# A change to a kernel

A Trainium2 kernel in Tile. Each change is traced through the code before it is run; then its result is given, and at the end why.

## The inputs

From the reference program:

~~~python
D_MODEL = 1024
BATCH = 1
SEQ = 512
DEPTH = 2
N_META = 16
CHUNK = 128
PAD_FRONT = (-N_META) % CHUNK
RET_HEADS = 4
RET_QK_DIM = D_MODEL // 8
RET_V_DIM = 2 * RET_QK_DIM
RET_QK_W = RET_HEADS * RET_QK_DIM
RET_V_W = RET_HEADS * RET_V_DIM
CONV_CH = D_MODEL
CONV_WIDTH = 31
MIX_IN_EVEN = 2 * RET_QK_W + 2 * RET_V_W + 2 * CONV_CH
MIX_OUT_EVEN = RET_V_W + CONV_CH
RET_DECAY_OFFSET = 5.0
ROPE_BASE = 10000.0
SB_HEADS = 16
SB_HEAD_DIM = D_MODEL // SB_HEADS
D_FF = 4 * D_MODEL
EPS = 1e-6
N_EVEN = (DEPTH + 1) // 2
N_ODD = DEPTH // 2
kernel_name = "hybrid_retention_conformer_stickbreaking_trunk"
_first_inputs = setup_inputs
_drawn_inputs = setup_inputs
def setup_inputs(seed: int = 0) -> dict:
    key = jax.random.key(seed)
    ks = jax.random.split(key, 17)
    nrm = lambda kk, shape, s: jax.random.normal(kk, shape, jnp.float32) * s
    return {
        "x": nrm(ks[0], (BATCH, SEQ, D_MODEL), 1.0),
        "meta": nrm(ks[1], (N_META, D_MODEL), 1.0),
        "norm_mix_g": 1.0 + nrm(ks[2], (DEPTH, D_MODEL), 0.02),
        "norm_mlp_g": 1.0 + nrm(ks[3], (DEPTH, D_MODEL), 0.02),
        "even_w_in": nrm(ks[4], (N_EVEN, D_MODEL, MIX_IN_EVEN), D_MODEL ** -0.5),
        "even_ret_gn_g": 1.0 + nrm(ks[5], (N_EVEN, RET_HEADS, RET_V_DIM), 0.02),
        "even_conv_w": nrm(ks[6], (N_EVEN, CONV_WIDTH, CONV_CH), CONV_WIDTH ** -0.5),
        "even_conv_b": nrm(ks[7], (N_EVEN, CONV_CH), 0.01),
        "even_conv_ln_g": 1.0 + nrm(ks[8], (N_EVEN, CONV_CH), 0.02),
        "even_conv_ln_b": nrm(ks[9], (N_EVEN, CONV_CH), 0.01),
        "even_w_out": nrm(ks[10], (N_EVEN, MIX_OUT_EVEN, D_MODEL), MIX_OUT_EVEN ** -0.5),
        "odd_w_qkv": nrm(ks[11], (N_ODD, D_MODEL, 3 * D_MODEL), D_MODEL ** -0.5),
        "odd_q_norm_g": 1.0 + nrm(ks[12], (N_ODD, SB_HEAD_DIM), 0.02),
        "odd_k_norm_g": 1.0 + nrm(ks[13], (N_ODD, SB_HEAD_DIM), 0.02),
        "odd_w_o": nrm(ks[14], (N_ODD, D_MODEL, D_MODEL), D_MODEL ** -0.5),
        "mlp_w1": nrm(ks[15], (DEPTH, D_MODEL, D_FF), D_MODEL ** -0.5),
        "mlp_w2": nrm(ks[16], (DEPTH, D_FF, D_MODEL), D_FF ** -0.5),
    }
def setup_inputs(seed=0):
    import zlib
    import numpy as np
    out = dict(_first_inputs(seed))
    spreads = {}
    factors = {'norm_mlp_g': 2.674,
     'even_ret_gn_g': 6.556,
     'even_conv_b': 6.871,
     'even_conv_ln_g': 5.792,
     'even_conv_ln_b': 8.0,
     'odd_q_norm_g': 8.0,
     'odd_k_norm_g': 8.0}
    for name, (base, spread) in spreads.items():
        noise = np.random.default_rng([zlib.crc32(name.encode()), seed]).standard_normal(out[name].shape)
        drawn = base * np.exp(spread * noise) if base else spread * noise
        out[name] = __import__('jax').numpy.asarray(drawn.astype(out[name].dtype))
    for name, factor in factors.items():
        out[name] = (out[name] * factor).astype(out[name].dtype)
    return out
def setup_inputs(seed=0):
    import zlib
    import numpy as np
    out = dict(_drawn_inputs(seed))
    spreads = {}
    factors = {'even_ret_gn_g': 32.522,
     'even_conv_ln_g': 33.714,
     'even_conv_ln_b': 47.635,
     'odd_q_norm_g': 200.0,
     'odd_k_norm_g': 200.0,
     'norm_mlp_g': 2.932,
     'odd_w_qkv': 4.457,
     'odd_w_o': 4.507}
    for name, (base, spread) in spreads.items():
        noise = np.random.default_rng([zlib.crc32(name.encode()), seed]).standard_normal(out[name].shape)
        drawn = base * np.exp(spread * noise) if base else spread * noise
        out[name] = __import__('jax').numpy.asarray(drawn.astype(out[name].dtype))
    for name, factor in factors.items():
        out[name] = (out[name] * factor).astype(out[name].dtype)
    return out
~~~

## The kernel

This version passes the check below. Parts that the changes do not touch are left out, as marked.

~~~python
import math
from contextlib import ExitStack
import numpy as np
import concourse.bass as bass
import concourse.tile as tile
from concourse import mybir
from concourse._compat import with_exitstack
F32 = mybir.dt.float32
F32R = mybir.dt.float32r
BF16 = mybir.dt.bfloat16
AF = mybir.ActivationFunctionType
ALU = mybir.AluOpType
PSUM = bass.MemoryType.PSUM
P = 128
SEQ = 512
NMETA = 16
T = SEQ + NMETA
HT = T // 2
D = 1024
NK = D // P
DFF = 4 * D
TAPS = 31
TAS = [2,3,3,4,4,5,5,5]
TAP = .68
WAIT = (2, 2, 2, 1)
LW = (3,3)
CAP = 2
SD = 5
UP = 48
WARM, LAG, RK = 10, 2, 1
ZS, TS, VS = (0, 2, 4, 6), (9, 10, 11, 13), (15, 17)
KW, AW, VW = (3, 3), 11, 2
ES, MS = (24, 29), 22
ATT = {}
for a_ in range(2):
    for q_ in range(4):
        ATT.setdefault(12 * a_ + ZS[q_], []).append(("Z", a_, q_))
        ATT.setdefault(12 * a_ + TS[q_], []).append(("T", a_, 3 - q_))
    for i_, kb_ in enumerate(((3, 2), (1, 0))):
        ATT.setdefault(12 * a_ + VS[i_], []).append(("V", a_, kb_))
    ATT.setdefault(ES[a_], []).append(("E", a_))
ATT.setdefault(MS, []).append(("M",))
EPS = 1e-6
RH = 4
SBH = 16
PC_NORM = 0
PC_QN = PC_NORM + 4 * NK
PC_KN = PC_QN + 1
PC_CONVW = PC_KN + 1
PC_CONVB = PC_CONVW + NK * TAPS
PC_LNG = PC_CONVB + NK
PC_LNB = PC_LNG + NK
PC_GN = PC_LNB + NK
NPC = PC_GN + NK
CC_ID = 0
CC_ONE = CC_ID + P
CC_BLK = CC_ONE + P
CC_CAUS = CC_BLK + P
CC_COS = CC_CAUS + P
CC_SIN = CC_COS + T
CC_MASK = CC_SIN + T
CC_KDEC = CC_MASK + RH * P
CC_S = CC_KDEC + RH
CC_S2 = CC_S + RH
NCC = CC_S2 + RH
RET_LOGG = [math.log1p(-(2.0 ** (-5.0 - h))) for h in range(RH)]
RET_GC = [math.exp(P * lg) for lg in RET_LOGG]
DBG = None
KA = 6
# ... lines 70 to 88 left out
MLP_STEPS = [(1, 0), (1, 1), (2, 0), (1, 2), (2, 1), (1, 3), (2, 2), (2, 3)]
def mlp_units(layer):
    units = []
    for which, c in MLP_STEPS:
        for m in range(NK):
            if which == 1:
                units.append((f"w1_{layer}", 0, c * D + m * P))
            else:
                units.append((f"w2_{layer}", c * D, m * P))
    return units
@with_exitstack
def trunk(ctx, tc, xT, wts, par, con, out):
    nc = tc.nc
    pool = lambda name, **kw: ctx.enter_context(tc.tile_pool(name=name, **kw))
    cp = pool("const", bufs=1)
    wp = pool("wts", bufs=2)
    sp = pool("small", bufs=2)
    act = pool("act", bufs=1)
    def psums():
        st = ExitStack()
        return (st, st.enter_context(tc.tile_pool(name="pmm", bufs=2, space=PSUM, reuse_waits="tile")),
                st.enter_context(tc.tile_pool(name="pax", bufs=4, space=PSUM, reuse_waits="tile")))
    psum, pmm, pax = psums()
    pt = cp.tile([P, PC_CONVW], F32, name="pt")
    ca = cp.tile([P, CC_COS], F32, name="ca")
    ident = ca[:, CC_ID:CC_ID + P]
    ones = ca[:, CC_ONE:CC_ONE + P]
    col = lambda c: pt[:, c:c + 1]
    mcol = lambda c: ptm[:, c - PC_CONVW:c - PC_CONVW + 1]
    h = [act.tile([P, T], F32, name=f"h{m}") for m in range(NK)]
# ... lines 119 to 121 left out
    def load(n=1):
        u = len(raws)
        raws.append(wp.tile([P, NK, P], F32, tag="raw", name=f"raw{u}", bufs=2))
        for i in range(n):
            ks = slice(i * NK // n, (i + 1) * NK // n)
            nc.sync.dma_start(raws[u][:, ks], wts[u, :, ks])
    def prepare(n=1):
        u = state["unit"]
        if u == len(order):
            return
        state["unit"] = u + 1
        if u == len(raws):
            load()
        raw = raws[u]
        hi = wp.tile([P, NK, P], F32R, tag="whi", name=f"whi{u}", bufs=3)
        lo = wp.tile([P, NK, P], F32R, tag="wlo", name=f"wlo{u}", bufs=3)
        att = order[u][0] in ("w_qkv", "w_oa")
        copy = nc.vector.tensor_copy if att or u == 0 else nc.scalar.copy
        eng = nc.gpsimd if 3 <= u < UP or att else nc.vector
        if eng is nc.vector:
            between.spent(1.1)
        ready.append((order[u][0], hi, lo))
        def part(i):
            ks = slice(i * NK // n, (i + 1) * NK // n)
            copy(hi[:, ks], raw[:, ks])
            eng.tensor_tensor(lo[:, ks], raw[:, ks], hi[:, ks].bitcast(F32), ALU.subtract)
        part(0)
        return lambda: [part(i) for i in range(1, n)]
    def weights(what, ahead=True):
        name, hi, lo = ready.pop(0)
        assert name == what, (name, what)
        if ahead:
            prepare()
        return hi, lo
    def two(ap):
        return ap.rearrange("p (a b) -> p a b", a=2)
    class Between:
        def __init__(self):
            self.chains, self.fill, self.left, self.put_off = [], None, 0.0, []
        def later(self, us, op, *args):
            self.put_off.append((us, op, args))
# ... lines 163 to 180 left out
        def spent(self, us):
            self.left -= us
        def chain_up(self):
            while self.chains or self.put_off:
                self.chains = [c for c in self.chains if next(c, self) is not self]
                late, self.put_off = self.put_off, []
                for _, op, args in late:
                    op(*args)
        def finish(self):
            self.chain_up()
            for _ in self.fill:
                pass
            self.fill = None
    between = Between()
    def products(ps, w, k, x, first, last):
        hi, lo = w
        for t, (a, b) in enumerate(((hi, x[0]), (hi, x[1]), (lo, x[0]))):
            for sl, p in ps:
                nc.tensor.matmul(p, a[:, k, :], b[:, sl], start=(first and t == 0), stop=(last and t == 2))
    def gemm(what, x, n, at=NK):
        w = weights(what)
        ps = pmm.tile([P, 2, 512], F32, tag="mm", name=f"mm{state['unit']}")
        width = HT if n == T else SEQ
        halves = [(slice(i * width, i * width + width), ps[:, i, :width]) for i in range(n // width)]
        for k in range(NK):
            if k == at:
                between.chain_up()
            products(halves, w, k, x[k], k == 0, k == NK - 1)
            if k % 2:
                between.step()
        return ps[:, :, :HT] if n == T else ps[:, 0, :SEQ]
    def v2(ap, n):
        return two(ap) if n == T else ap
    def new_set(pl, tag, name):
        return [
            (pl.tile([P, T], F32R, tag=f"{tag}h{k}", name=f"{name}h{k}"),
             pl.tile([P, T], F32R, tag=f"{tag}l{k}", name=f"{name}l{k}"))
            for k in range(NK)
        ]
    def split(dst, src, n):
        nc.scalar.copy(dst[0][:, :n], src)
        nc.vector.tensor_tensor(dst[1][:, :n], src, dst[0][:, :n].bitcast(F32), ALU.subtract)
    def split_g(dst, src, g, n):
        nc.scalar.activation(dst[0][:, :n], src, AF.Copy, scale=g)
        nc.vector.scalar_tensor_tensor(
            dst[1][:, :n], src, g, dst[0][:, :n].bitcast(F32), ALU.mult, ALU.subtract)
    class Sum:
        def __init__(self, name, n):
            self.acc, self.name, self.n, self.i = None, name, n, 0
        def add(self, src):
            if self.acc is None:
                self.acc = src
                return
            new = sp.tile([P, T], F32, tag="sum", name=f"{self.name}s{self.i}")
            self.i += 1
            nc.gpsimd.tensor_tensor(new[:, :self.n], self.acc, src, ALU.add)
            self.acc = new[:, :self.n]
        def total(self, dst, scale, bias=0.0, banks=None):
            w = HT if self.n == T else SEQ
            for hf in range(self.n // w):
                sl = slice(hf * w, hf * w + w)
                pool_, tag = banks or (pax, "ax")
                ps = pool_.tile([P, 512], F32, tag=tag, name=f"{self.name}ps{hf}")[:, :w]
                nc.tensor.matmul(ps, ones, self.acc[:, sl], start=True, stop=True)
                nc.vector.tensor_scalar(dst[:, sl], ps, scale, bias, ALU.mult, ALU.add)
    def square(src, n, name):
        sq = sp.tile([P, T], F32, tag="sq", name=name)
        nc.scalar.activation(sq[:, :n], src, AF.Square)
        return sq[:, :n]
    def rsqrt_table(y, t, xv):
        nc.scalar.activation(y, xv, AF.Abs_reciprocal_sqrt)
        nc.scalar.activation(t, y, AF.Square)
    def rsqrt_newton(y, t, xv):
        nc.vector.scalar_tensor_tensor(t, t, -0.5, xv, ALU.mult, ALU.mult)
        nc.vector.scalar_tensor_tensor(y, t, 1.5, y, ALU.add, ALU.mult)
    def rsqrt(dst, xv, shape, name, pl=None, tag="rs"):
        full = [P, shape[1]] if shape[1] < SEQ else [P, T]
        t = (pl or sp).tile(full, F32, tag=f"{tag}t", name=f"{name}t", bufs=1)[:, :shape[1]]
        rsqrt_table(dst, t, xv)
        rsqrt_newton(dst, t, xv)
    def rstd(sums, name, scaled=False, pl=None, tag="rb", banks=None):
        n = sums.n
        xv = sp.tile([P, T], F32, tag="xv", name=f"{name}xv", bufs=1)
        sums.total(xv, 1.0 / D, EPS, banks)
        rb = (pl or sp).tile([P, T], F32, tag=tag, name=f"{name}rb", bufs=1)
        rsqrt(rb[:, :n], xv[:, :n], [P, n], name)
        if scaled:
            nc.vector.tensor_scalar(xv[:, :n], xv[:, :n], EPS, None, ALU.mult)
            return rb, xv
        return rb
    def residual(what, x, n, norm=None, xset=None, name="", keep=True):
        s = Sum(name, n) if norm is not None else None
        for m in range(NK):
            ps = gemm(what, x, n)
            nc.vector.tensor_tensor(v2(h[m][:, :n], n), ps, v2(h[m][:, :n], n), ALU.add)
            if norm is not None:
                split_g(xset[m], h[m][:, :n], col(PC_NORM + norm * NK + m), n)
                s.add(square(h[m][:, :n], n, f"{name}q{m}"))
        return s
    poolA = ExitStack()
    actA = poolA.enter_context(tc.tile_pool(name="actA", bufs=1, reuse_waits="tile"))
    mix = ExitStack()
    mp = mix.enter_context(tc.tile_pool(name="mix", bufs=1, reuse_waits="tile"))
    mp2 = mix.enter_context(tc.tile_pool(name="mix2", bufs=2, reuse_waits="tile"))
    ctm = mp.tile([P, NCC - CC_COS], F32, name="ctm")
    ptm = mp.tile([P, NPC - PC_CONVW], F32, name="ptm")
    ct = lambda c, n=1: ctm[:, c - CC_COS:c - CC_COS + n]
    HW = T + TAPS - 1
    hdn = [mp.tile([P, HW], F32, name=f"hdn{j}") for j in range(NK)]
    setA = new_set(actA, "A", "xn")
    setB = new_set(act, "B", "og")
    engines = {nc.tensor.engine, nc.vector.engine, nc.scalar.engine, nc.gpsimd.engine}
    manual = ExitStack()
    manual.enter_context(tc.manual_schedule(engines=engines))
    oz = cp.tile([P, 2], F32, name="oz")
# ... lines 296 to 299 left out
    idle = mp2.tile([P, T], F32, tag="rox", name="idle").bitcast(BF16)[:, :512]
    nc.vector.memset(idle, 0.0)
    ps = pax.tile([P, 512], F32, tag="ax", name="idle_ps")
    for _ in range(WARM):
        nc.tensor.matmul(ps, idle[:, :P], idle, start=True, stop=True)
    for j in range(NK):
        nc.gpsimd.memset(hdn[j][:, T:], 0.0)
    nc.sync.dma_start(pt, par[:, :PC_CONVW])
    nc.sync.dma_start(h[0], xT[0])
    load(2)
    for m in range(1, NK):
        if m == LAG + 1:
            load()
        nc.sync.dma_start(h[m], xT[m])
    nc.sync.dma_start(ca, con[:, :CC_COS])
    load()
    nc.sync.dma_start(ptm, par[:, PC_CONVW:])
# ... lines 317 to 319 left out
    def open_block():
        ws.append(weights("w_in", False))
        ps = pmm.tile([P, 2, 512], F32, tag="mm", name=f"mm0_{len(ws)}")
        ps01.append((ps, [(slice(f * HT, f * HT + HT), ps[:, f, :HT]) for f in range(2)]))
    def follow(i, m):
        products(ps01[i][1], ws[i], m, setA[m], m == 0, m == NK - 1)
    for m in range(NK):
        if m == 0:
            rest = prepare(2)
            open_block()
        split_g(setA[m], h[m], col(PC_NORM + m), T)
        if m % 2:
            sq = mp2.tile([P, T], F32, tag="kr", name=f"n0q{m}")
            nc.vector.tensor_tensor(sq, h[m], h[m], ALU.mult)
        else:
            sq = mp2.tile([P, T], F32, tag="qr", name=f"n0q{m}")
            nc.scalar.activation(sq, h[m], AF.Square)
        s.add(sq)
        if m == 0:
            rest()
        follow(0, m)
        if m == LAG:
            prepare()
            open_block()
            for k in range(m):
                follow(1, k)
        if m >= LAG:
            follow(1, m)
    prepare()
    prepare()
    ysum = Sum("ys", T)
    gated_in = []
    def conv(j):
        x = hdn[j]
        tap = lambda s: mcol(PC_CONVW + j * TAPS + TAPS - 1 - s)
        acc = [mp2.tile([P, T], F32, tag=f"acc{e}", name=f"acc{j}_{e}", bufs=1) for e in range(3)]
        TA = TAS[j]
        side = list(range(TA))
        for s in range(TA, TAPS):
            a = acc[s % 2]
            if s < TA + 2:
                nc.vector.tensor_scalar(a, x[:, s:s + T], tap(s), None, ALU.mult)
            else:
                nc.vector.scalar_tensor_tensor(a, x[:, s:s + T], tap(s), a, ALU.mult, ALU.add)
            yield TAP
            if side and (s - TA) % SD == 1:
                e = side.pop(0)
                if e == 0:
                    nc.scalar.activation(acc[2], x[:, 0:T], AF.Identity, scale=tap(0), bias=mcol(PC_CONVB + j))
                    continue
                t = mp2.tile([P, T], F32, tag="ctap", name=f"ctap{j}_{e}", bufs=1)
                nc.scalar.activation(t, x[:, e:e + T], AF.Copy, scale=tap(e))
                nc.gpsimd.tensor_tensor(acc[2], acc[2], t, ALU.add)
        nc.vector.tensor_tensor(x[:, :T], acc[0], acc[1], ALU.add)
        nc.gpsimd.tensor_tensor(x[:, :T], x[:, :T], acc[2], ALU.add)
        ysum.add(x[:, :T])
        yield TAP
    def wait(n):
        for _ in range(n):
            yield
    free = []
    def conv_all():
        for j in range(NK):
            while len(gated_in) <= j:
                yield None
            yield from conv(j)
        yield from wait(LW[0])
        mu = mp2.tile([P, T], F32, tag="ctap", name="mu", bufs=1)
        ysum.total(mu, 1.0 / D)
        yield 0.8
        s = Sum("ln", T)
        for j in range(NK):
            y = hdn[j][:, :T]
            nc.vector.tensor_tensor(y, y, mu, ALU.subtract)
            s.add(square(y, T, f"lnq{j}"))
            yield 0.65
            if j % 2:
                yield None
        yield from wait(LW[1])
        xv = sp.tile([P, T], F32, tag="xv", name="lnxv", bufs=1)
        s.total(xv, 1.0 / D, EPS)
        yield 0.8
        yield None
        rl = mp2.tile([P, T], F32, tag="acc2", name="lnrb", bufs=1)
        t = sp.tile([P, T], F32, tag="rst", name="lnt", bufs=1)
# ... lines 405 to 411 left out
        free.append(sets)
        sg = {}
        for j in range(NK + 3):
            if j >= 3:
                hi, lo = sets[j - 3]
                nc.vector.tensor_tensor(lo, hdn[j - 3][:, :T], hi.bitcast(F32), ALU.subtract)
                yield 0.65
            if 2 <= j < NK + 2:
                y = hdn[j - 2][:, :T]
                nc.vector.tensor_tensor(y, y, sg.pop(j - 2), ALU.mult)
                nc.scalar.copy(sets[j - 2][0], y)
                yield 0.65
            if j < NK:
                y = hdn[j][:, :T]
                sg[j] = mp2.tile([P, T], F32, tag=("acc0", "acc1", "sg")[j % 3], name=f"lsg{j}", bufs=1 + j % 3 // 2)
                nc.vector.tensor_tensor(y, y, rl, ALU.mult)
                nc.scalar.activation(sg[j], y, AF.Sigmoid, scale=mcol(PC_LNG + j), bias=mcol(PC_LNB + j))
                nc.gpsimd.tensor_scalar(y, y, mcol(PC_LNG + j), mcol(PC_LNB + j), ALU.mult, ALU.add)
                yield 0.65
            yield None
    def normed(parts, name):
        t = mp2.tile([P, T], F32, tag="xnf", name=name, bufs=1)
        for sl, ps in parts:
            v = (lambda x: two(x)) if sl.stop - sl.start == T else (lambda x: x)
            nc.vector.tensor_tensor(v(t[:, sl]), ps, v(rb0[:, sl]), ALU.mult)
        between.spent(0.65)
        return t
    whole = lambda ps: [(slice(0, T), ps)]
    def gate(j, parts):
        t = normed(parts, f"gt{j}")
        sg = mp2.tile([P, T], F32, tag="sg", name=f"sg{j}")
        nc.scalar.activation(sg, t, AF.Sigmoid)
        nc.gpsimd.tensor_tensor(sg, sg, rb0, ALU.mult)
        return sg
    def value(j, ps, sg):
        nc.vector.tensor_tensor(two(hdn[j][:, :T]), ps, two(sg), ALU.mult)
        gated_in.append(j)
        between.spent(0.65)
    w = weights("w_in", False)
    halves = [(slice(f * HT, f * HT + HT), pax.tile([P, 512], F32, tag="ax", name=f"mm2_{f}")[:, :HT]) for f in range(2)]
# ... lines 452 to 458 left out
    sg = gate(1, halves)
# ... lines 460 to 463 left out
        sg = gate(j, whole(gemm("w_in", setA, T)))
# ... lines 465 to 468 left out
    CH = [(512, 16), (384, P), (256, P), (128, P), (0, P)]
    def rotary(ps, name):
        xs = mp2.tile([P, T], F32, tag="rox", name=f"{name}x")
        r = mp2.tile([P, T], F32, tag=name[0] + "r", name=f"{name}r")
        nc.scalar.copy(two(xs[0:64, :]), ps[64:128])
        nc.scalar.copy(two(xs[64:128, :]), ps[0:64])
        nc.vector.tensor_tensor(two(r), ps, two(cos), ALU.mult)
        nc.gpsimd.tensor_tensor(xs, xs, sin, ALU.mult)
        nc.gpsimd.tensor_tensor(r, r, xs, ALU.add)
        between.spent(0.65)
        return r
    def head(hd):
        kr = rotary(gemm("w_in", setA, T), f"k{hd}")
        qr = rotary(gemm("w_in", setA, T), f"q{hd}")
        vt = []
        for e in range(2):
            pv = gemm("w_in", setA, T)
            v = mp2.tile([P, T], F32, tag=f"vT{e}", name=f"vT{hd}_{e}", bufs=1)
            nc.vector.tensor_tensor(two(v), pv, two(rb0), ALU.mult)
            vt.append(v)
            between.spent(0.65)
        between.chains.append(retention(hd, kr, qr, vt))
    held = {}
    def retention(hd, kr, qr, vt):
# ... lines 493 to 495 left out
        mv = mp2.tile([P, 5, 2], F32, tag="mv", name=f"mv{hd}", bufs=2)
# ... lines 497 to 499 left out
        for c in range(len(CH) + 1):
            if c < len(CH):
                c0, n = CH[c]
                cs = slice(c0, c0 + n)
                pv = pax.tile([P, 512], F32, tag="ax", name=f"pv{hd}_{c}")
# ... lines 505 to 508 left out
                st = mp2.tile([P, P], F32, tag="st", name=f"st{hd}_{c}")
                nc.vector.tensor_tensor(st[:n, :n], pv[:n, 384:384 + n], mask[:n, :n], ALU.mult)
                vk = mp2.tile([P, 2 * P], F32, tag="vk", name=f"vk{hd}_{c}")
                nc.scalar.copy(vk[:n], pv[:n, :2 * P])
                kt = mp2.tile([P, P], F32, tag="kt", name=f"kt{hd}_{c}")
                nc.scalar.activation(kt[:n], pv[:n, 2 * P:3 * P], AF.Copy, scale=kdec[:n])
                new = cs, n, st, vk, kt
            if old:
                cs, n, st, vk, kt = old
                b = c - 1
                po = pax.tile([P, 512], F32, tag="ax", name=f"po{hd}_{b}")
# ... lines 520 to 522 left out
                if b < 4:
                    nc.tensor.matmul(po[:, 256:], kt[:n], vk[:n], start=True, stop=True)
                    st_ = mp2.tile([P, 256], F32, tag="P", name=f"P{hd}_{b}")
# ... lines 526 to 530 left out
                bs = mp2.tile([P, 6], F32, tag="bs", name=f"bs{hd}_{b}")
                nc.vector.bn_stats(bs[:n], po[:n, :256])
                nc.vector.bn_aggr(mv[:n, b, :], bs[:n])
                o = mp2.tile([P, 256], F32, tag=f"o{b}", name=f"o{hd}_{b}")
# ... lines 535 to 537 left out
            yield 1.7, 1.2
            yield from wait(WAIT[hd] - 1)
        sc = ct(CC_S + hd)
        sc2 = ct(CC_S2 + hd)
        xv = mp2.tile([P, 5], F32, tag="gxv", name=f"gxv{hd}")
        nc.vector.tensor_scalar(xv, mv[:, :, 1], sc2, EPS, ALU.mult, ALU.add)
        rs = mp2.tile([P, 5], F32, tag="grs", name=f"grs{hd}")
        t = mp2.tile([P, 5], F32, tag="gnt", name=f"gnt{hd}")
# ... lines 546 to 549 left out
        nc.vector.tensor_scalar(rs, rs, sc, None, ALU.mult)
        for c, (c0, n) in enumerate(CH):
            nc.vector.tensor_scalar(os_[c][:n], os_[c][:n], mv[:n, c, 0:1], rs[:n, c:c + 1], ALU.subtract, ALU.mult)
        yield 0, 2.2
        yield None
        held[hd] = os_
    def gating(hd):
        for e in range(2):
            t = normed(whole(gemm("w_in", setA, T)), f"rgt{hd}_{e}")
            sg = mp2.tile([P, T], F32, tag="sg", name=f"rsg{hd}_{e}")
            nc.scalar.activation(sg, t, AF.Sigmoid)
            g = mp2.tile([P, T], F32, tag="gs", name=f"gs{hd}_{e}")
            between.later(0.7, nc.vector.scalar_tensor_tensor, g, t, mcol(PC_GN + 2 * hd + e), sg, ALU.mult, ALU.mult)
            between.chains.append(gated(hd, e, g))
    def gated(hd, e, g):
        yield None
        while hd not in held:
            yield None
        es = slice(e * P, (e + 1) * P)
        px_ = pax.tile([P, 512], F32, tag="ax", name=f"px{hd}_{e}")
        pt_ = pax.tile([P, 512], F32, tag="ax", name=f"pt{hd}_{e}")
        for c, (c0, n) in enumerate(CH):
            d = px_[:, :NMETA] if c == 0 else pt_[:, c0:c0 + P]
            nc.tensor.transpose(d, held[hd][c][:n, es], ident[:n, :n])
        nc.vector.tensor_tensor(g[:, :SEQ], pt_, g[:, :SEQ], ALU.mult)
        nc.vector.tensor_tensor(g[:, SEQ:], px_[:, :NMETA], g[:, SEQ:], ALU.mult)
        hi, lo = setB[2 * hd + e]
        nc.scalar.copy(hi, g)
        between.later(0.65, nc.vector.tensor_tensor, lo, g, hi.bitcast(F32), ALU.subtract)
        yield 0.6, 0.8
    head(0)
# ... lines 581 to 586 left out
    gating(3)
    free.append(True)
    def plus(m, ps):
        nc.vector.tensor_tensor(two(h[m]), ps, two(h[m]), ALU.add)
        between.spent(0.65)
    for m in range(NK):
        plus(m, gemm("w_out", setB, T, NK - 2 if m == 0 else NK))
    between.finish()
    setC = free[1]
# ... lines 596 to 599 left out
    if DBG:
        DBG("h_mix0", h)
    NQ, MW = 4, 32
    blk = ca[:, CC_BLK:CC_BLK + P]
    caus = cp.tile([P, P], BF16, name="caus")
    nc.vector.tensor_copy(caus, ca[:, CC_CAUS:CC_CAUS + P])
    idb = cp.tile([P, P], BF16, name="idb")
    nc.vector.tensor_copy(idb, ident)
    def mlp(layer, x, s, n, mine, after):
        rb = None
        with tc.tile_pool(name=f"mlp{layer}", bufs=1, reuse_waits="tile") as pl, tc.tile_pool(name=f"mlpt{layer}", bufs=2, reuse_waits="tile") as pt2:
            hid = {}
            res = None
            for which, c in MLP_STEPS:
                if which == 1:
                    hid[c] = new_set(*(mine if c % 2 == 0 else (pl, "C")), f"hid{layer}{c}")
                    for m in range(NK):
                        if rb is None:
                            early = [gemm(f"w1_{layer}", x, n)]
                            rb = rstd(s, f"m{layer}")
                        ps = early.pop(0) if early else gemm(f"w1_{layer}", x, n)
                        r = pt2.tile([P, T], F32, tag="r", name=f"r{layer}{c}{m}")[:, :n]
                        q = pt2.tile([P, T], F32, tag="q", name=f"q{layer}{c}{m}")[:, :n]
                        nc.vector.scalar_tensor_tensor(v2(r, n), ps, 0.0, v2(rb[:, :n], n), ALU.max, ALU.mult)
                        dh, dl = hid[c][m]
                        nc.scalar.activation(dh[:, :n], r, AF.Square)
                        nc.scalar.activation(q, r, AF.Square)
                        nc.vector.tensor_tensor(dl[:, :n], q, dh[:, :n].bitcast(F32), ALU.subtract)
                elif c < 3:
                    residual(f"w2_{layer}", hid[c], n)
                else:
                    res = after(hid[c])
        return res
    setE = None
    def after0(x):
        nonlocal setE
        setE = new_set(act, "B", "x2")
        return residual("w2_0", x, T, 1, setE, "n2")
# ... lines 638 to 643 left out
    ap1 = att.enter_context(tc.tile_pool(name="att1", bufs=1, reuse_waits="tile"))
    ap2 = att.enter_context(tc.tile_pool(name="att2", bufs=2, reuse_waits="tile"))
    attp = ExitStack()
    pat = attp.enter_context(tc.tile_pool(name="pat", bufs=3, space=PSUM, reuse_waits="tile"))
    ppo = attp.enter_context(tc.tile_pool(name="ppo", bufs=1, space=PSUM, reuse_waits="tile"))
    pqk = attp.enter_context(tc.tile_pool(name="pqk", bufs=4, space=PSUM, reuse_waits="tile"))
    manual = ExitStack()
    manual.enter_context(tc.manual_schedule(engines=engines))
    Eb = [ap1.tile([P, T - P * q], F32, name=f"E{q}") for q in range(NQ)]
    Wm = [ap1.tile([P, NQ, 2, MW], F32, name=f"Wm{b}") for b in range(2)]
    vT = ap1.tile([P, T + MW], F32, name="vT")
    KQ = [256, 256, 384, 512]
    wTh = [ap1.tile([P, KQ[k]], F32R, name=f"wTh{k}") for k in range(4)]
    wTl = [ap1.tile([P, KQ[k]], F32R, name=f"wTl{k}") for k in range(4)]
    mTh = ap1.tile([P, SEQ], F32R, name="mTh")
    mTl = ap1.tile([P, SEQ], F32R, name="mTl")
    vm = [ap1.tile([P, 2, 2, 64], F32R, name=f"vm{b}") for b in range(2)]
    oT = [ap1.tile([P, SEQ], F32, name=f"oT{p}") for p in range(8)]
    e2t = ap1.tile([P, NQ, 2], F32, name="e2t")
    def clear():
        for q in range(NQ):
            nc.gpsimd.memset(Eb[q][:, 0:1], 1.0)
        nc.gpsimd.memset(vT[:, T:], 0.0)
        for t in (wTh[0][:, P:], wTl[0][:, P:], mTh, mTl, vm[0], vm[1]):
            nc.gpsimd.memset(t.bitcast(F32), 0.0)
        for t in Wm:
            nc.gpsimd.memset(t, 0.0)
    def gemm_parts(what, x, n, ks=range(NK), w=None, each=None):
        hi, lo, at = w or (*weights(what), 0)
        state["part"] = state.get("part", 0) + 1
        width = HT if n == T else SEQ
        parts = []
        for hf in range(n // width):
            ps = pqk.tile([P, 512], F32, tag="qk", name=f"qk{state['part']}_{hf}")
            parts.append((slice(hf * width, hf * width + width), ps[:, :width]))
        for i, k in enumerate(ks):
            products(parts, (hi, lo), at + i, x[k], i == 0, i == len(ks) - 1)
            between.step(0.68)
            if each:
                each(k)
        return parts
    def bank(name, tag="at"):
        return pat.tile([P, 512], F32, tag=tag, name=name)
    def queries(p):
        (_, ps), = gemm_parts("w_qkv", setE, SEQ)
        raw = sp.tile([P, T], F32, tag="sum", name=f"qraw{p}")[:, :SEQ]
        nc.scalar.copy(raw, ps)
        hl = ap1.tile([P, 2, SEQ], F32R, tag="qhl", name=f"qhl{p}")
        xv = ap2.tile([P, NQ, 2], F32, tag="qxv", name=f"qxv{p}")
        if p == 0:
            token_norm()
        def chain():
            nc.scalar.activation(hl[:, 0], raw, AF.Copy, scale=col(PC_QN))
            yield
            nc.vector.scalar_tensor_tensor(hl[:, 1], raw, col(PC_QN), hl[:, 0].bitcast(F32), ALU.mult, ALU.subtract)
            pq = bank(f"pq{p}")
            for q in range(NQ):
                nc.tensor.transpose(pq[:, q * P:(q + 1) * P], raw[:, q * P:(q + 1) * P], ident)
            sq = sp.tile([P, T], F32, tag="sq", name=f"qsq{p}")[:, :SEQ]
            nc.scalar.activation(sq, pq, AF.Square)
            yield from wait(2)
            nc.vector.tensor_reduce(xv, sq.rearrange("p (q a d) -> p q a d", q=NQ, a=2), mybir.AxisListType.X, ALU.add)
            nc.vector.scalar_tensor_tensor(xv, xv, 1.0 / 64, e2t, ALU.mult, ALU.add)
            Q2 = []
            for a in range(2):
                rows = slice(64 * a, 64 * a + 64)
                q2 = ap2.tile([P, 2, SEQ], F32R, tag=f"Q2{a}", name=f"Q2_{p}{a}")
                for hf in range(2):
                    nc.sync.dma_start(q2[64 * hf:64 * hf + 64].bitcast(F32), hl[rows].bitcast(F32))
                Q2.append(q2)
            got[p] = [Q2]
        between.chains.append(chain())
        return xv
    def keys(p, qxv):
        raw = sp.tile([P, T], F32, tag="sum", name=f"kraw{p}")
        xv = ap1.tile([P, T], F32, tag="hxv", name=f"kxv{p}")
        y = ap1.tile([P, T], F32, tag="hy", name=f"ky{p}")
        t = sp.tile([P, T], F32, tag="rst", name=f"k{p}t", bufs=1)
        parts = gemm_parts("w_qkv", setE, T)
        for sl, ps in parts:
            nc.scalar.copy(raw[:, sl], ps)
        sq = sp.tile([P, T], F32, tag="sq", name=f"ksq{p}")
        nc.gpsimd.tensor_tensor(sq, raw, raw, ALU.mult)
        def chain():
            yield from wait(KW[0])
            for sl, ps in parts:
                pq = bank(f"pk{p}{sl.start}")[:, :HT]
                nc.tensor.matmul(pq, blk, sq[:, sl], start=True, stop=True)
                nc.vector.scalar_tensor_tensor(xv[:, sl], pq, 1.0 / 64, e2[:, sl], ALU.mult, ALU.add)
            qy = ap2.tile([P, NQ, 2], F32, tag="qy", name=f"qy{p}")
            qt = ap2.tile([P, NQ, 2], F32, tag="qt", name=f"qt{p}")
            rsqrt_table(qy, qt, qxv)
            rsqrt_table(y, t, xv)
            yield from wait(KW[1])
            rsqrt_newton(qy, qt, qxv)
            ys = ap2.tile([P, 2, NQ, 2], F32, tag="qs", name=f"qs{p}")
            nc.vector.tensor_scalar(ys[:, 0], qy, -0.125, None, ALU.mult)
            nc.vector.tensor_scalar(ys[:, 1], qy, 0.125, None, ALU.mult)
            yield
            nc.vector.scalar_tensor_tensor(t, t, -0.5, xv, ALU.mult, ALU.mult)
            yield
            nc.vector.scalar_tensor_tensor(y, t, 1.5, y, ALU.add, ALU.mult)
            yield
            nc.vector.scalar_tensor_tensor(y, raw, col(PC_KN), y, ALU.mult, ALU.mult)
            hl = ap1.tile([P, 2, T], F32R, tag="khl", name=f"khl{p}")
            nc.scalar.copy(hl[:, 0], y)
            yield
            nc.vector.tensor_tensor(hl[:, 1], y, hl[:, 0].bitcast(F32), ALU.subtract)
            K2 = []
            for a in range(2):
                rows = slice(64 * a, 64 * a + 64)
                k2 = ap2.tile([P, T], F32R, tag=f"K2{a}", name=f"K2_{p}{a}")
                for hf in range(2):
                    nc.sync.dma_start(k2[64 * hf:64 * hf + 64].bitcast(F32), hl[rows, hf].bitcast(F32))
                K2.append(k2)
            got[p] += [K2, ys]
        between.chains.append(chain())
    def values(p):
        for sl, ps in gemm_parts("w_qkv", setE, T, each=done if p == 7 else None):
            nc.vector.tensor_tensor(vT[:, sl], ps, rb[:, sl], ALU.mult)
        nc.gpsimd.tensor_copy(vT[:, SEQ + MW:], vT[:, SEQ:T])
        vs = ap2.tile([P, 4, 2, 2, 64], F32R, tag="vs", name=f"vs{p}")
        def chain():
            yield from wait(VW)
            pk = bank(f"pv{p}")
            for c in range(4):
                nc.tensor.transpose(pk[:, c * P:(c + 1) * P], vT[:, c * P:(c + 1) * P], ident)
            pk4 = pk.rearrange("p (c a d) -> p c a d", c=4, a=2)
            nc.scalar.copy(vs[:, :, :, 0, :], pk4)
            yield
            nc.vector.tensor_tensor(vs[:, :, :, 1, :], pk4, vs[:, :, :, 0, :].bitcast(F32), ALU.subtract)
            pm = bank(f"pm{p}")
            nc.tensor.transpose(pm[:MW + NMETA, 0:P], vT[:, SEQ:], ident)
            m = vm[p % 2]
            for a in range(2):
                r = slice(32 * a, 32 * a + NMETA)
                src = pm[r, a * 64:(a + 1) * 64]
                nc.scalar.copy(m[r, a, 0, :], src)
            yield
            for a in range(2):
                r = slice(32 * a, 32 * a + NMETA)
                src = pm[r, a * 64:(a + 1) * 64]
                nc.vector.tensor_tensor(m[r, a, 1, :], src, m[r, a, 0, :].bitcast(F32), ALU.subtract)
        between.chains.append(chain())
        between.chains.append(attend(p, vs))
    got = {}
    def attend(p, vs):
        yield from wait(AW)
        while len(got.get(p, ())) < 3:
            yield
        Q2, K2, ys = got.pop(p)
        wm = Wm[p % 2]
        Ws = {}
        po = {}
        def Z(a, q):
            n = T - P * q
            nx = n - NMETA
            E = Eb[q]
            kp = ap2.tile([P, n], F32, tag=f"kp{q}", name=f"kp{p}{a}{q}", bufs=1)
            sg = ap2.tile([P, n], F32, tag=f"sp{q}", name=f"sp{p}{a}{q}")
            if q == 0:
                parts = [(0, HT, 0), (HT, HT, 0)]
            else:
                w = max(n, 256)
                parts = [(T - w, w, w - n)]
            off = 0
            for i, (k0, w, skip) in enumerate(parts):
                pz = bank(f"pz{p}{a}{q}{i}")
                for t in range(2):
                    nc.tensor.matmul(pz[:, :w], Q2[a][:, t, q * P:(q + 1) * P], K2[a][:, k0:k0 + w],
                                     start=(t == 0), stop=(t == 1 and i > 0))
                if i == 0:
                    nc.tensor.matmul(pz[:, skip:skip + P], idb, caus, start=False, stop=True)
                m = w - skip
                nc.scalar.activation(kp[:, off:off + m], pz[:, skip:w], AF.Sigmoid, scale=ys[:, 0, q, a:a + 1])
                nc.scalar.activation(sg[:, off:off + m], pz[:, skip:w], AF.Sigmoid, scale=ys[:, 1, q, a:a + 1])
                off += m
            yield
            nc.vector.tensor_tensor_scan(E[:, 1:n], kp[:, :n - 1], zero.to_broadcast([P, n - 1]), 1.0, ALU.mult, ALU.add)
            nc.vector.tensor_tensor(sg, sg, E, ALU.mult)
            nc.gpsimd.tensor_copy(wm[:, q, a, :NMETA], sg[:, nx:n])
            Ws[a, q] = sg
        def turn(a, kb):
            nq = (kb + 1) * P
            px = bank(f"pw{p}{a}{kb}")
            for q in range(kb + 1):
                nc.tensor.transpose(px[:, q * P:(q + 1) * P], Ws[a, q][:, (kb - q) * P:(kb - q + 1) * P], ident)
            nc.scalar.copy(wTh[kb][:, :nq], px[:, :nq])
            yield
            nc.vector.tensor_tensor(wTl[kb][:, :nq], px[:, :nq], wTh[kb][:, :nq].bitcast(F32), ALU.subtract)
        def V(a, kbs):
            if a not in po:
                po[a] = ppo.tile([P, 512], F32, tag="po", name=f"po{p}{a}")
            for kb in kbs:
                for t, wt in enumerate((wTh, wTl)):
                    nc.tensor.matmul(po[a][:, :KQ[kb]], vs[:, kb, a], wt[kb], start=(kb == 3 and t == 0), stop=False)
            yield
        def meta_turn():
            pm = bank(f"pmt{p}")
            for q in range(NQ):
                nc.tensor.transpose(pm[:2 * MW, q * P:(q + 1) * P], wm[:, q], ident)
            nc.scalar.copy(mTh[:2 * MW], pm[:2 * MW])
            yield
            nc.vector.tensor_tensor(mTl[:2 * MW], pm[:2 * MW], mTh[:2 * MW].bitcast(F32), ALU.subtract)
        def meta(a):
            for t, wt in enumerate((mTh, mTl)):
                nc.tensor.matmul(po[a], vm[p % 2][:, a], wt, start=False, stop=(t == 1))
            me, other = slice(64 * a, 64 * a + 64), slice(64 * (1 - a), 64 * (1 - a) + 64)
            tmp = ap2.tile([P, SEQ], F32, tag="otmp", name=f"otmp{p}{a}", bufs=1)
            nc.scalar.copy(tmp[me], po[a][other])
            yield
            nc.vector.tensor_tensor(oT[p][me], po[a][me], tmp[me], ALU.add)
        do = {"Z": Z, "T": turn, "V": V, "M": meta_turn, "E": meta}
        late = []
        for at in range(max(ATT) + 2):
            now = [do[what](*args) for what, *args in ATT.get(at, ())]
            for g in now:
                next(g)
            for g in late:
                next(g, None)
            late = now
            yield
    def token_norm():
        nonlocal rb, e2
        rb, e2 = rstd(s, "n2", True, banks=(pat, "at"))
        pe = bank("pe2")
        for q in range(NQ):
            nc.tensor.matmul(pe[:, q:q + 1], s.acc[:, q * P:(q + 1) * P], ones[:, 0:1], start=True, stop=True)
        for a in range(2):
            nc.vector.tensor_scalar(e2t[:, :, a], pe[:, :NQ], EPS / D, EPS * EPS, ALU.mult, ALU.add)
    setO = []
    def done(k):
        setO.append((act.tile([P, T], F32R, tag=f"Bh{k}", name=f"oSh{k}"), act.tile([P, T], F32R, tag=f"Bl{k}", name=f"oSl{k}")))
        if k < KA:
            hi, lo = (t[:, :SEQ] for t in setO[k])
            nc.vector.tensor_copy(hi, oT[k])
            nc.gpsimd.tensor_tensor(lo, oT[k], hi.bitcast(F32), ALU.subtract)
    rb = e2 = None
    clear()
# ... lines 883 to 885 left out
    for m in range(NK):
        (_, ps), = gemm_parts("w_oa", setO, SEQ, range(KA))
        nc.vector.tensor_tensor(h[m][:, :SEQ], ps, h[m][:, :SEQ], ALU.add)
    between.chain_up()
    for p in range(KA, 8):
# ... lines 891 to 894 left out
    actA = poolA.enter_context(tc.tile_pool(name="actA", bufs=1, reuse_waits="tile"))
# ... lines 896 to 898 left out
    for m in range(NK):
        if m % (NK // kb) == 0:
            w = weights("w_ob")
        (_, ps), = gemm_parts("w_ob", setO, SEQ, range(KA, NK), (*w, m % (NK // kb) * kb))
        nc.vector.tensor_tensor(h[m][:, :SEQ], ps, h[m][:, :SEQ], ALU.add)
        split_g(setF[m], h[m][:, :SEQ], col(PC_NORM + 3 * NK + m), SEQ)
        s.add(square(h[m][:, :SEQ], SEQ, f"n3q{m}"))
    attp.close()
    psum, pmm, pax = psums()
    def after1(x):
        for m in range(NK):
            ps = gemm("w2_1", x, SEQ)
            nc.vector.tensor_tensor(h[m][:, :SEQ], ps, h[m][:, :SEQ], ALU.add)
            nc.sync.dma_start(out[m], h[m][:, :SEQ])
    mlp(1, setF, s, SEQ, (act, "B"), after1)
# ... lines 914 to 965 left out
def build(arrays):
    import concourse.bacc as bacc
    nc = bacc.Bacc("TRN2", target_bir_lowering=False, num_devices=1)
    ins = {n: nc.dram_tensor(n, v.shape, F32, kind="ExternalInput").ap() for n, v in arrays.items()}
    out = nc.dram_tensor("out", (NK, P, SEQ), F32, kind="ExternalOutput").ap()
    with tile.TileContext(nc) as tc:
        trunk(tc, ins["xT"], ins["wts"], ins["par"], ins["con"], out)
    return nc
def kernel(**inputs):
    from concourse.bass_utils import run_bass_kernel_spmd
    arrays = layout(**inputs)
    nc = build(arrays)
    r = run_bass_kernel_spmd(nc, [arrays], core_ids=[0]).results[0]["out"]
    r = np.asarray(r).reshape(D, SEQ)
    return np.ascontiguousarray(r.T[::-1])[None]
~~~

## The check

Each version is built for the chip and then run in the instruction-level simulator with its race detector on. The run must end, and the outputs must be finite and agree with the reference within bounds. A version can fail by a data race, a semaphore race, a deadlock, NaN or inf, wrong values, a read of memory that it has not written, or a refusal by the build. The simulator fills memory that was never written with NaN and refuses most reads of bytes that still belong to an earlier tile. Tile gives a tile its slot at its first write; tiles of one tag take their slots in the order in which the code first writes them, while other ready work may be reordered; a deadlock over slots is found when the kernel is built.

## Change 1, to the kernel above

~~~diff
--- before.py
+++ after.py
@@ -20,17 +20,17 @@
 NK = D // P
 DFF = 4 * D
 TAPS = 31
-TAS = [2,3,3,4,4,5,5,5]
-TAP = .68
-WAIT = (2, 2, 2, 1)
-LW = (3,3)
+TAS = [3, 3, 3, 4, 4, 5, 6, 6]
+TAP = 0.69
+WAIT = (2, 2, 1, 1)
+LW = (4, 3)
 CAP = 2
 SD = 5
-UP = 48
-WARM, LAG, RK = 10, 2, 1
-ZS, TS, VS = (0, 2, 4, 6), (9, 10, 11, 13), (15, 17)
-KW, AW, VW = (3, 3), 11, 2
-ES, MS = (24, 29), 22
+UP = 46
+WARM, LAG, RK = 10, 2, 0
+ZS, TS, VS = (0, 3, 5, 6), (9, 10, 11, 13), (16, 17)
+KW, AW, VW = (3, 4), 11, 4
+ES, MS = (25, 30), 22
 ATT = {}
 for a_ in range(2):
     for q_ in range(4):
@@ -323,20 +323,22 @@
         ps01.append((ps, [(slice(f * HT, f * HT + HT), ps[:, f, :HT]) for f in range(2)]))
     def follow(i, m):
         products(ps01[i][1], ws[i], m, setA[m], m == 0, m == NK - 1)
+    def squared(m):
+        sq = mp2.tile([P, T], F32, tag="qk"[m % 2] + "r", name=f"n0q{m}")
+        if m % 2:
+            nc.vector.tensor_tensor(sq, h[m], h[m], ALU.mult)
+        else:
+            nc.scalar.activation(sq, h[m], AF.Square)
+        s.add(sq)
     for m in range(NK):
         if m == 0:
             rest = prepare(2)
             open_block()
         split_g(setA[m], h[m], col(PC_NORM + m), T)
-        if m % 2:
-            sq = mp2.tile([P, T], F32, tag="kr", name=f"n0q{m}")
-            nc.vector.tensor_tensor(sq, h[m], h[m], ALU.mult)
-        else:
-            sq = mp2.tile([P, T], F32, tag="qr", name=f"n0q{m}")
-            nc.scalar.activation(sq, h[m], AF.Square)
-        s.add(sq)
-        if m == 0:
+        if m == 1:
             rest()
+        if m:
+            squared(m - 1)
         follow(0, m)
         if m == LAG:
             prepare()
@@ -345,6 +347,7 @@
                 follow(1, k)
         if m >= LAG:
             follow(1, m)
+    squared(NK - 1)
     prepare()
     prepare()
     ysum = Sum("ys", T)
@@ -354,7 +357,14 @@
         tap = lambda s: mcol(PC_CONVW + j * TAPS + TAPS - 1 - s)
         acc = [mp2.tile([P, T], F32, tag=f"acc{e}", name=f"acc{j}_{e}", bufs=1) for e in range(3)]
         TA = TAS[j]
-        side = list(range(TA))
+        def aside():
+            nc.scalar.activation(acc[2], x[:, 0:T], AF.Identity, scale=tap(0), bias=mcol(PC_CONVB + j))
+            for s in range(1, TA):
+                yield
+                t = mp2.tile([P, T], F32, tag="ctap", name=f"ctap{j}_{s}", bufs=1)
+                nc.scalar.activation(t, x[:, s:s + T], AF.Copy, scale=tap(s))
+                nc.gpsimd.tensor_tensor(acc[2], acc[2], t, ALU.add)
+        side = aside()
         for s in range(TA, TAPS):
             a = acc[s % 2]
             if s < TA + 2:
@@ -362,14 +372,10 @@
             else:
                 nc.vector.scalar_tensor_tensor(a, x[:, s:s + T], tap(s), a, ALU.mult, ALU.add)
             yield TAP
-            if side and (s - TA) % SD == 1:
-                e = side.pop(0)
-                if e == 0:
-                    nc.scalar.activation(acc[2], x[:, 0:T], AF.Identity, scale=tap(0), bias=mcol(PC_CONVB + j))
-                    continue
-                t = mp2.tile([P, T], F32, tag="ctap", name=f"ctap{j}_{e}", bufs=1)
-                nc.scalar.activation(t, x[:, e:e + T], AF.Copy, scale=tap(e))
-                nc.gpsimd.tensor_tensor(acc[2], acc[2], t, ALU.add)
+            if (s - TA) % SD == 1:
+                next(side, None)
+        for _ in side:
+            pass
         nc.vector.tensor_tensor(x[:, :T], acc[0], acc[1], ALU.add)
         nc.gpsimd.tensor_tensor(x[:, :T], x[:, :T], acc[2], ALU.add)
         ysum.add(x[:, :T])
@@ -600,7 +606,6 @@
     if DBG:
         DBG("h_mix0", h)
     NQ, MW = 4, 32
-    blk = ca[:, CC_BLK:CC_BLK + P]
     caus = cp.tile([P, P], BF16, name="caus")
     nc.vector.tensor_copy(caus, ca[:, CC_CAUS:CC_CAUS + P])
     idb = cp.tile([P, P], BF16, name="idb")
@@ -650,21 +655,22 @@
     manual = ExitStack()
     manual.enter_context(tc.manual_schedule(engines=engines))
     Eb = [ap1.tile([P, T - P * q], F32, name=f"E{q}") for q in range(NQ)]
-    Wm = [ap1.tile([P, NQ, 2, MW], F32, name=f"Wm{b}") for b in range(2)]
-    vT = ap1.tile([P, T + MW], F32, name="vT")
+    Wm = [ap1.tile([P, NQ, 2, 2 * MW], F32, name=f"Wm{b}") for b in range(2)]
+    vT = ap1.tile([P, SEQ + 4 * MW], F32, name="vT")
     KQ = [256, 256, 384, 512]
     wTh = [ap1.tile([P, KQ[k]], F32R, name=f"wTh{k}") for k in range(4)]
     wTl = [ap1.tile([P, KQ[k]], F32R, name=f"wTl{k}") for k in range(4)]
-    mTh = ap1.tile([P, SEQ], F32R, name="mTh")
-    mTl = ap1.tile([P, SEQ], F32R, name="mTl")
+    mT = ap1.tile([P, SEQ], F32R, name="mT")
     vm = [ap1.tile([P, 2, 2, 64], F32R, name=f"vm{b}") for b in range(2)]
     oT = [ap1.tile([P, SEQ], F32, name=f"oT{p}") for p in range(8)]
     e2t = ap1.tile([P, NQ, 2], F32, name="e2t")
+    blk = ap1.tile([P, P], F32R, name="blk")
     def clear():
+        nc.vector.tensor_copy(blk, ca[:, CC_BLK:CC_BLK + P])
         for q in range(NQ):
             nc.gpsimd.memset(Eb[q][:, 0:1], 1.0)
         nc.gpsimd.memset(vT[:, T:], 0.0)
-        for t in (wTh[0][:, P:], wTl[0][:, P:], mTh, mTl, vm[0], vm[1]):
+        for t in (wTh[0][:, P:], wTl[0][:, P:], vm[0], vm[1]):
             nc.gpsimd.memset(t.bitcast(F32), 0.0)
         for t in Wm:
             nc.gpsimd.memset(t, 0.0)
@@ -717,22 +723,26 @@
     def keys(p, qxv):
         raw = sp.tile([P, T], F32, tag="sum", name=f"kraw{p}")
         xv = ap1.tile([P, T], F32, tag="hxv", name=f"kxv{p}")
-        y = ap1.tile([P, T], F32, tag="hy", name=f"ky{p}")
-        t = sp.tile([P, T], F32, tag="rst", name=f"k{p}t", bufs=1)
         parts = gemm_parts("w_qkv", setE, T)
         for sl, ps in parts:
             nc.scalar.copy(raw[:, sl], ps)
         sq = sp.tile([P, T], F32, tag="sq", name=f"ksq{p}")
+        sh = (ap1.tile([P, T], F32R, tag="hy", name=f"ksh{p}"), sp.tile([P, T], F32R, tag="rst", name=f"ksl{p}", bufs=1))
+        nc.scalar.activation(sh[0], raw, AF.Square)
         nc.gpsimd.tensor_tensor(sq, raw, raw, ALU.mult)
+        nc.gpsimd.tensor_tensor(sh[1], sq, sh[0].bitcast(F32), ALU.subtract)
         def chain():
             yield from wait(KW[0])
             for sl, ps in parts:
                 pq = bank(f"pk{p}{sl.start}")[:, :HT]
-                nc.tensor.matmul(pq, blk, sq[:, sl], start=True, stop=True)
+                for i in range(2):
+                    nc.tensor.matmul(pq, blk, sh[i][:, sl], start=(i == 0), stop=(i == 1))
                 nc.vector.scalar_tensor_tensor(xv[:, sl], pq, 1.0 / 64, e2[:, sl], ALU.mult, ALU.add)
             qy = ap2.tile([P, NQ, 2], F32, tag="qy", name=f"qy{p}")
             qt = ap2.tile([P, NQ, 2], F32, tag="qt", name=f"qt{p}")
             rsqrt_table(qy, qt, qxv)
+            y = ap1.tile([P, T], F32, tag="hy", name=f"ky{p}")
+            t = sp.tile([P, T], F32, tag="rst", name=f"k{p}t", bufs=1)
             rsqrt_table(y, t, xv)
             yield from wait(KW[1])
             rsqrt_newton(qy, qt, qxv)
@@ -761,7 +771,8 @@
     def values(p):
         for sl, ps in gemm_parts("w_qkv", setE, T, each=done if p == 7 else None):
             nc.vector.tensor_tensor(vT[:, sl], ps, rb[:, sl], ALU.mult)
-        nc.gpsimd.tensor_copy(vT[:, SEQ + MW:], vT[:, SEQ:T])
+        nc.gpsimd.tensor_copy(vT[:, SEQ + MW:SEQ + 2 * MW], vT[:, SEQ:SEQ + MW])
+        nc.gpsimd.tensor_copy(vT[:, SEQ + 2 * MW:], vT[:, SEQ:SEQ + 2 * MW])
         vs = ap2.tile([P, 4, 2, 2, 64], F32R, tag="vs", name=f"vs{p}")
         def chain():
             yield from wait(VW)
@@ -773,15 +784,15 @@
             yield
             nc.vector.tensor_tensor(vs[:, :, :, 1, :], pk4, vs[:, :, :, 0, :].bitcast(F32), ALU.subtract)
             pm = bank(f"pm{p}")
-            nc.tensor.transpose(pm[:MW + NMETA, 0:P], vT[:, SEQ:], ident)
+            nc.tensor.transpose(pm[:, 0:P], vT[:, SEQ:], ident)
             m = vm[p % 2]
             for a in range(2):
-                r = slice(32 * a, 32 * a + NMETA)
+                r = slice(64 * a, 64 * a + 64)
                 src = pm[r, a * 64:(a + 1) * 64]
                 nc.scalar.copy(m[r, a, 0, :], src)
             yield
             for a in range(2):
-                r = slice(32 * a, 32 * a + NMETA)
+                r = slice(64 * a, 64 * a + 64)
                 src = pm[r, a * 64:(a + 1) * 64]
                 nc.vector.tensor_tensor(m[r, a, 1, :], src, m[r, a, 0, :].bitcast(F32), ALU.subtract)
         between.chains.append(chain())
@@ -821,7 +832,8 @@
             yield
             nc.vector.tensor_tensor_scan(E[:, 1:n], kp[:, :n - 1], zero.to_broadcast([P, n - 1]), 1.0, ALU.mult, ALU.add)
             nc.vector.tensor_tensor(sg, sg, E, ALU.mult)
-            nc.gpsimd.tensor_copy(wm[:, q, a, :NMETA], sg[:, nx:n])
+            twice = wm[:, q, a].rearrange("p (i m) -> p i m", i=2)[:, :, :NMETA]
+            nc.gpsimd.tensor_copy(twice, sg[:, nx:n].unsqueeze(1).to_broadcast([P, 2, NMETA]))
             Ws[a, q] = sg
         def turn(a, kb):
             nq = (kb + 1) * P
@@ -841,13 +853,14 @@
         def meta_turn():
             pm = bank(f"pmt{p}")
             for q in range(NQ):
-                nc.tensor.transpose(pm[:2 * MW, q * P:(q + 1) * P], wm[:, q], ident)
-            nc.scalar.copy(mTh[:2 * MW], pm[:2 * MW])
-            yield
-            nc.vector.tensor_tensor(mTl[:2 * MW], pm[:2 * MW], mTh[:2 * MW].bitcast(F32), ALU.subtract)
+                nc.tensor.transpose(pm[:, q * P:(q + 1) * P], wm[:, q], ident)
+            nc.scalar.copy(mT, pm)
+            yield
+            for a in range(2):
+                lo = slice(64 * a + MW, 64 * a + 2 * MW)
+                nc.vector.tensor_tensor(mT[lo], pm[lo], mT[lo].bitcast(F32), ALU.subtract)
         def meta(a):
-            for t, wt in enumerate((mTh, mTl)):
-                nc.tensor.matmul(po[a], vm[p % 2][:, a], wt, start=False, stop=(t == 1))
+            nc.tensor.matmul(po[a], vm[p % 2][:, a], mT, start=False, stop=True)
             me, other = slice(64 * a, 64 * a + 64), slice(64 * (1 - a), 64 * (1 - a) + 64)
             tmp = ap2.tile([P, SEQ], F32, tag="otmp", name=f"otmp{p}{a}", bufs=1)
             nc.scalar.copy(tmp[me], po[a][other])
~~~

### Trace

**Step 1. The hunks.**
- Constants: `TAS`, `TAP`, `WAIT[2]`, `LW[0]`, `UP`, `RK`, `ZS`, `VS[0]`, `KW[1]`, `VW` and `ES`. They move emission points only.
- `squared(m)`: squares are emitted one block later (tags `qr`/`kr`), and `rest()` moves to m=1.
- `conv`: generator `aside` replaces the list `side` (tags `acc2`, `ctap`).
- `blk`: now an F32R tile of `ap1`, written in `clear`.
- `Wm` widens to [P,4,2,64] and `vT` to 640 columns. `mT` replaces `mTh` and `mTl`.
- `keys`: `sh` pair on tags `hy` and `rst`, with `y` and `t` created later.
- `values`: two copies, a 128-row transpose and 64-row `vm` writes.
- `Z`, `meta_turn`, `meta`: doubled meta weights and one matmul.

**Step 2. First norm.** Does a matmul meet weights not yet split? `prepare(2)` runs `part(0)`, which covers k=0..3. At m=0, `follow(0, 0)` reads k=0. At m=1, `rest()` writes k=4..7 before `follow(0, 1)`, and k=4 is first read at m=4. `squared(0)` runs at m=1, `squared(6)` at m=7 and `squared(7)` after the loop, so eight squares enter the sum in the old order. Each square is consumed one add later at most, so two slots per tag suffice. The line creating `s` is left out, but the old loop already called `s.add` there.

**Step 3. Conv.** With TA=3, s runs 3..30 and `next(side)` fires at s-TA=1,6,11,16,21,26. The first does tap 0, the next two do taps 1 and 2, and later calls return None. With TA=6, s-TA reaches 24, giving five calls (taps 0..4). `for _ in side: pass` emits tap 5 before `x[:, :T]` is overwritten. TA=5 has calls at 1,6,11,16,21, so all five taps run. `acc[2]` is first written by tap 0, which carries the bias. Vector taps TA..30 plus side taps 0..TA-1 make 31. Both `acc[0]` and `acc[1]` get a first write from `s < TA + 2`.

**Step 4. WAIT[2]=1, RK, UP.** `wait(0)` yields nothing, so head 2's retention advances one chunk per turn. Its `o2_b` tiles take slots of `o0_b`. `o2_0` was already written two turns after head 2's first chunk, so the readers of `o0` had to be emitted ahead of it. Parts of retention and the head order are left out. The use of `RK` is also left out. `UP` picks vector or gpsimd for a subtract whose operands are all SBUF.

**Step 5. Keys.** `sh[0]` is Square rounded to F32R. `sh[1] = sq - sh[0]`, with `sq` in fp32 on gpsimd, so hi+lo restores the square. `blk` is F32R written by `tensor_copy`. The factor 1/64 implies ones, which are exact (layout is left out). Both operands are F32R, `start=(i == 0)`, `stop=(i == 1)`, N=264.

Could the `hy` slot cycle? `y` is first written by `rsqrt_table(y, t, xv)`, after all four matmuls reading `sh` are emitted. `ksh` of p+1 comes after keys(p+1), 24 steps later than `ksh` of p. `y`'s last read is the `hl[:, 1]` subtract: chain turns 0..2 wait, 3 banks, 7 newton, 11 subtract. 11 < 24. `rst` behaves alike, and `token_norm` uses it before keys(0). `kraw`'s last read is at turn 10, and `kraw` of p+1 comes at 24 on two `sum` slots shared with `qraw`, so the tile that takes its slot is far later.

**Step 6. Meta values.** `memset(vT[:, T:])` zeroes 528..639. `vT` 512..527 holds the meta tokens. Copy one puts 512..543 at 544..575, and copy two puts 512..575 at 576..639. Copy two reads copy one's output on gpsimd. The Trainium skill warns only about different cores' partitions there, and each lane stays in its own partition; tile dependencies are also tracked. Source and destination are disjoint. After the transpose, rows 0..15, 32..47, 64..79 and 96..111 are the meta tokens and the rest are zero. `m[r, a]` takes rows 64a..64a+63 and head a's columns; the other rows of `vm` keep the memset zero.

**Step 7. Meta weights.** `twice` is [P,2,16] of `wm[:, q, a]`, at offsets 0 and 32. The source is an SBUF broadcast with step 0 in the free dimension. Gaps stay zero from the memset of `Wm`. `wm[:, q]` has 128 columns, so the transpose fills all 128 rows of `pm`, row 64a+32i+m. `nc.scalar.copy(mT, pm)` writes all of `mT`, so no memset is missed. Then rows 32..63 and 96..127 become `pm - hi`. This is elementwise in place with one PSUM input, so there is no second PSUM source and no 2-port mode.

For a=0 the product gives v·w_hi from rows 0..15 and v·w_lo from rows 32..47, for both `vm` halves. This equals the two old matmuls. For a=1, rows 64..127 do the same. Output is 512 fp32, one bank, and bits were set by V's `start=True` at kb=3, width 512.

**Step 8. Attention schedule.** Step's body is partly left out; taking one turn per k, a pair lasts 24. In local steps, the last Z is at 6 and finishes at 7, T at 9,10,11,13 finishes at 14, and V is at 16,17. For a=1, Z is at 12,15,17,18 (done 19), T at 21,22,23,25 (done 26), V at 28,29 and E at 30. M at 22 comes after 19, its subtract is at 23, and E(0) is at 25. `po[0]` is last read at 26 and `po[1]` starts at 28. `po[1]` ends at 31; the next pair's V is at 24+16=40. `mT` is rewritten at 46, after 30.

**Step 9. Banks of `pat`, three.** Step 22 holds T's bank from 21, T's at 22 and `pmt`: three. Step 23 also reaches three before the late reads free two. With `VW`=4 the values chain of the next pair allocates at local 17 and 18 and ends at 19, beside Z banks read at once. That is at most two or three. The query chain's `pq` falls at 22 after T's older bank is freed: three. No fourth is held.

**Step 10. `oT` before `done`.** Counted from the end of values(5), `oT[5]` is written at turn 11+31=42. `done(5)` runs in values(7) after turn 45. Three turns of slack remain, so it is written first. `vm`, `vs`, Q2, K2 and `ys` reused by p+2 are rewritten at 47 or later (Q2 at 35), and their last reads are at 41, 40, 29, 29, 29.

**Step 11. Space.** Growth is `Wm` +2048, `vT` +320, `blk` +512 and `mT` -2048, net +832 bytes. Visible attention-phase tiles are act 50688, wts 32768, small 14784, const about 2704, `ap1` 56864 and `ap2` 51520, in all 209328 against about 212,800. About 3,500 bytes are left for anything unseen.

**Step 12. Weighing.** No step leads to a failure. The riskiest new access is `meta`'s read of all 128 rows of `mT` without a memset. It is closed by `nc.scalar.copy(mT, pm)` over a `pm` fully written by 128-column transposes. The leftover risk lies in the unseen use of `RK`, the unseen emission turns and the thin space margin. The forecast is that the version passes.

Verdict before the run: it passes the check (chance of passing: 82 in 100).

### Result

The version passed the check.

## Why change 1 passed

A near version read memory that it had not written, or went out of bounds:

~~~text
RuntimeError: Attempt to read data for sbuf tensor mT_8564 (id: 948) accessed memory that's potentially conflicting with
  - hid02l5_6124 (line 217, id: 729)
~~~

From that version to this one (the hunks that bear on the fault; 4 others are left out):

~~~diff
--- before.py
+++ after.py
@@ -31,5 +31,5 @@
 ZS, TS, VS = (0, 3, 5, 6), (9, 10, 11, 13), (16, 17)
 KW, AW, VW = (3, 4), 11, 4
-ES, MS = (23, 30), 23
+ES, MS = (25, 30), 22
 ATT = {}
 for a_ in range(2):
~~~

The easiest place to break is the first read of `mT`. The change drops the memsets of `mTh` and `mTl`, so `nc.scalar.copy(mT, pm)` in `meta_turn` must be issued before `meta(0)` multiplies by `mT`.

The near version had `ES, MS = (23, 30), 23`. `ATT.setdefault(ES[a_], [])` runs inside the loop and `("M",)` is appended after it, so slot 23 of `ATT` lists `("E", 0)` first, then `("T", 1, 1)`, then `("M",)`. `attend` calls `next(g)` in that order. For pair 0 the matmul therefore read `mT` before any write. The message says so: the read hits bytes of `hid02l5_6124`, an earlier MLP tile. It names the two tensors; that the reader is pair 0's matmul follows from the code.

With `ES, MS = (25, 30), 22` the copy is issued at local step 22, the in-place subtract at 23 and `meta(0)` at 25. The copy covers all 128 rows, because each transpose of `wm[:, q]` has 128 columns.

The deciding rule comes from the code and the message: a tile must be written, in the order in which the code emits the instructions, before a matmul reads it. For the read of `mT`, Tile tracks dependencies only on writes already traced. In the kernel before the change, M at 22 preceded E at 24, and memsets also filled `mTh` and `mTl`.

On a chip. No chip run of this version is shown, and a pass in the simulator leaves that open.

The trace in hindsight. The forecast was right. Step 8 decided it with "M at 22" and "E(0) is at 25". Step 12 named the right tile but credited only `nc.scalar.copy(mT, pm)`; the order set by `ES, MS` is what puts that copy first.

One sentence is false: step 1 says that the constants "move emission points only". `TAS` also decides which taps `conv` runs on the vector engine and which on scalar and gpsimd, and `UP` picks the engine of the subtract in `prepare`, as steps 3 and 4 themselves treat them. Nothing in the forecast rests on that sentence. The byte total of 209328 and the growth of 832 recount exactly.

Step 4's inference about readers of `o0` rests on left-out head order, and it argues from an `o2_0` write two turns after head 2's first chunk, while the new wait puts it at one. Steps 8 to 10 assume one turn per k, which step's left-out body decides. The pass settles, for the build and the simulator, the doubts over `RK`, the bank count and the about 3,500 bytes left.

To carry over. When a change removes the memset of a tile and also moves the schedule slots of its writer and reader, list what each slot emits in order and confirm that, for the first pair, the writer comes first.
